# A change to a kernel

A Trainium2 kernel in raw Bass for eight cores. Each change is traced through the code before it is run; then its result is given, and at the end why.

## The inputs

From the reference program:

~~~python
D_MODEL = 2048
BATCH = 4
SEQ = 2048
DEPTH = 1
NORM_EPS = 1e-5
DILATED_CONFIGS = ((128, 1), (512, 4), (2048, 16))
N_ATTN_GROUPS = 3
ATTN_HEADS_PER_GROUP = 8
ATTN_HEAD_DIM = 128
ATTN_WIDTH = N_ATTN_GROUPS * ATTN_HEADS_PER_GROUP * ATTN_HEAD_DIM
ATTN_OUT_WIDTH = ATTN_HEADS_PER_GROUP * ATTN_HEAD_DIM
ATTN_BLOCK = 128
ROPE_DIMS = ATTN_HEAD_DIM // 4
ROPE_THETA = 500000.0
SSD_INNER = 2 * D_MODEL
SSD_HEAD_DIM = 64
SSD_HEADS = SSD_INNER // SSD_HEAD_DIM
SSD_GROUPS = 8
SSD_HEADS_PER_GROUP = SSD_HEADS // SSD_GROUPS
SSD_STATE = 128
SSD_CONV = 4
SSD_CHUNK = 128
SSD_CONV_CH = SSD_INNER + 2 * SSD_GROUPS * SSD_STATE
N_BRANCHES = 2
SPLIT_SIZES = (ATTN_WIDTH, ATTN_WIDTH, ATTN_WIDTH, ATTN_OUT_WIDTH, SSD_INNER, SSD_CONV_CH, SSD_HEADS, N_BRANCHES * D_MODEL)
D_IN_PROJ = sum(SPLIT_SIZES)
def setup_inputs(seed: int = 0) -> dict:
    key = jax.random.key(seed)
    ks = jax.random.split(key, 16)
    f32 = jnp.float32
    x = jax.random.normal(ks[0], (BATCH, SEQ, D_MODEL), f32)
    positions = (jnp.arange(SEQ, dtype=jnp.int32)[None, :]
                 + jax.random.randint(ks[1], (BATCH, 1), 0, 4096, dtype=jnp.int32))
    norm_w = 1.0 + 0.02 * jax.random.normal(ks[2], (DEPTH, D_MODEL), f32)
    w_in = jax.random.normal(ks[3], (DEPTH, D_MODEL, D_IN_PROJ), f32) * D_MODEL ** -0.5
    conv_w = jax.random.normal(ks[4], (DEPTH, SSD_CONV, SSD_CONV_CH), f32) * SSD_CONV ** -0.5
    conv_b = 0.02 * jax.random.normal(ks[5], (DEPTH, SSD_CONV_CH), f32)
    dt0 = jnp.exp(jax.random.uniform(ks[6], (DEPTH, SSD_HEADS), f32, math.log(1e-3), math.log(1e-1)))
    dt_bias = dt0 + jnp.log(-jnp.expm1(-dt0))
    a_log = jnp.log(jax.random.uniform(ks[7], (DEPTH, SSD_HEADS), f32, 1.0, 16.0))
    d_skip = 1.0 + 0.02 * jax.random.normal(ks[8], (DEPTH, SSD_HEADS), f32)
    ssd_norm_w = 1.0 + 0.02 * jax.random.normal(ks[9], (DEPTH, SSD_INNER), f32)
    w_attn_br = jax.random.normal(ks[10], (DEPTH, ATTN_OUT_WIDTH, D_MODEL), f32) * ATTN_OUT_WIDTH ** -0.5
    w_ssd_br = jax.random.normal(ks[11], (DEPTH, SSD_INNER, D_MODEL), f32) * SSD_INNER ** -0.5
    gate_b = 0.02 * jax.random.normal(ks[12], (DEPTH, N_BRANCHES, D_MODEL), f32)
    w_out = jax.random.normal(ks[13], (DEPTH, D_MODEL, D_MODEL), f32) * D_MODEL ** -0.5
    final_norm_w = 1.0 + 0.02 * jax.random.normal(ks[14], (D_MODEL,), f32)
    return {"x": x, "positions": positions, "norm_w": norm_w, "w_in": w_in, "conv_w": conv_w,
            "conv_b": conv_b, "dt_bias": dt_bias, "a_log": a_log, "d_skip": d_skip,
            "ssd_norm_w": ssd_norm_w, "w_attn_br": w_attn_br, "w_ssd_br": w_ssd_br,
            "gate_b": gate_b, "w_out": w_out, "final_norm_w": final_norm_w}
~~~

## The kernel

This version passes the check below. Parts that the changes do not touch are left out, as marked.

~~~python
import math
import numpy as np
import concourse.bass as bass
import concourse.mybir as mybir
from concourse.bass_utils import run_bass_kernel_spmd
F32 = mybir.dt.float32
BF16 = mybir.dt.bfloat16
I32 = mybir.dt.int32
AF = mybir.ActivationFunctionType
ALU = mybir.AluOpType
D = 2048
T = 2048
NB = T // 128
NO = 1024
KC = D // 128
EPS = 1e-5
DIL = (1, 4, 16)
QOFF, KOFF, VOFF, ZAOFF, ZSOFF, XBCOFF, DTOFF, GOFF = 0, 3072, 6144, 9216, 10240, 14336, 20480, 20544
# ... lines 19 to 26 stand in the diff
class Counts:
    def __init__(self, nc, known):
        self.nc = nc
        self.known = known
        self.sem = {}
        self.n = {}
        self.when = {}
# ... lines 34 to 38 left out
    def sig(self, name, *event, by=1):
        s = self.named(name)
        self.n[name] += by
        self.when[event] = (name, self.n[name])
        return s, by
    def at(self, *event):
        if self.known is None:
            return self.named("first_pass"), 1
        name, v = self.known[event]
        return self.named(name), v
class Mem:
    def __init__(self, nc):
# ... lines 51 to 57 stand in the diff
        self.cst_d = din("cst", [128, 1280])
# ... lines 59 to 64 stand in the diff
        self.YGT = nc.dram_tensor("YGT", [4096, NO], BF16, kind="Internal").ap()
        self.Gd = nc.dram_tensor("Gd", [4096, NO], BF16, kind="Internal").ap()
        def sb(name, shape, dt):
            return nc.alloc_sbuf_tensor(name, list(shape), dt)
        self.xnT = sb("xnT", [128, KC, T], BF16)
        self.W3 = [sb("wbf%d" % i, [128, 16, 256], BF16) for i in range(3)]
        self.cst = cst = sb("cst_s", [128, 1280], F32)
        self.cbf = cbf = sb("cbf", [128, 1024], BF16)
        self.stat = sb("stat", [128, 256], F32)
# ... lines 74 to 78 left out
        self.ident_f = cst[:, C_ID:C_ID + 128]
        self.U_f = cst[:, C_U:C_U + 128]
        self.SL_f = cst[:, C_SL:C_SL + 128]
        self.ident = cbf[:, C_ID:C_ID + 128]
# ... lines 83 to 90 stand in the diff
        self.Ctab = carve(40960, [128, T], F32)
        self.Stab = carve(49152, [128, T], F32)
        self.ra = carve(57344, [128, NO], F32)
        self.rb = carve(61440, [128, NO], F32)
        self.Sm = [carve(65536 + i * 2048, [128, 512], F32) for i in range(2)]
        self.P = [carve(69632 + i * 1024, [128, 512], BF16) for i in range(2)]
# ... lines 97 to 103 left out
        self.msk = carve(97280, [128, 640], F32)
        self.stt = [carve(99840 + i * 256, [128, 8, 8], F32) for i in range(2)]
        self.negm = [carve(100352 + i * 16, [128, 4], F32) for i in range(2)]
        self.mst = [carve(100384 + i * 256, [128, 8, 2, 4], F32) for i in range(2)]
        self.mx12 = [carve(100896 + i * 64, [128, 8, 2], F32) for i in range(2)]
        self.mm = [carve(101024 + i * 8, [128, 2], F32) for i in range(2)]
        self.ex = [carve(101040 + i * 24, [128, 3, 2], F32) for i in range(2)]
# ... lines 111 to 118 stand in the diff
        self.CT = [carve(24576 + i * 2048, [128, NO], BF16) for i in range(2)]
        self.z_tm = carve(28672, [128, 8, 512], BF16)
        self.ecs = carve(36864, [128, 8, 64], F32)
        self.wend = carve(38912, [128, 8, 64], F32)
# ... lines 123 to 135 left out
        self.st = [carve(69632 + i * 2048, [128, 512], F32) for i in range(2)]
# ... lines 137 to 165 left out
    def bank(self, i, n=1):
        return self.ps[:, i * 512:(i + n) * 512]
    def carve(self, off, shape, dt):
        n = 1
        for s_ in shape[1:]:
            n *= s_
        if dt == BF16:
            ap, nb = self.arena[:, off // 2: off // 2 + n], 2 * n
        else:
            ap, nb = self.arena[:, off // 2: off // 2 + 2 * n].bitcast(dt), 4 * n
        assert off + nb <= self.arena_b, (off, nb)
        if len(shape) == 3:
            ap = ap.rearrange("p (a b) -> p a b", a=shape[1])
        elif len(shape) == 4:
            ap = ap.rearrange("p (a b c) -> p a b c", a=shape[1], b=shape[2])
        return ap
def weight_tiles():
    out = []
    def w_in(label, *segs):
# ... lines 185 to 193 stand in the diff
    w_in(("dt",), (DTOFF, 64))
    for g in range(8):
        w_in(("b", g), (XBCOFF + 4096 + g * 128, 128))
        for wt in range(2):
            w_in(("x", g, wt), (XBCOFF + g * 512 + wt * 256, 256))
# ... lines 199 to 219 left out
def attn_units(hb, g):
    out = [("qk", "q", hb, g, ((ct, 1024, 2048),)) for ct in range(2)]
    if g == 2:
        out += [("qk", "k", hb, g, ((ct, lo, lo + 1024),)) for ct in range(2) for lo in (0, 1024)]
    else:
        lo = 512 if g == 1 else 896
        out.append(("qk", "k", hb, g, ((0, lo, 1024), (1, lo, 1024))))
# ... lines 227 to 241 stand in the diff
        for i in range(8):
            b = first[k + 1] + i
            slots[b].append(("s1", hb, g, i))
            slots[b + 1].append(("s2", hb, g, i))
            slots[b + 2].append(("s3", hb, g, i))
# ... lines 247 to 259 stand in the diff
        if runs and runs[-1][1] + runs[-1][2] == blk:
            runs[-1][2] += 1
        else:
            runs.append([bi, blk, 1])
# ... lines 264 to 286 left out
SLOT = {}
# ... lines 288 to 291 left out
def ssd_plan():
    out = []
    for g in range(9):
        if g < 8:
            units = [("conv", g, 4, 0), ("conv", g, 4, 1)] + [("conv", g, i, h) for i in range(4) for h in range(2)]
            units += [("conv", g, 5, 1), ("gate", 8 + g)] + [("z", g, wt, q) for q in range(2) for wt in range(2)]
        else:
            units = [("gate", p) for p in range(16, 32)]
# ... lines 300 to 345 left out
    for it in ATT + PLAN:
# ... lines 347 to 367 left out
def before(g, c, n=1):
    q = g * 8 + c - n
    return (q // 8, q % 8) if q >= 0 else None
def sp_program(SP, m, ev):
    def stage(n):
        if n >= len(WHALF):
            return
        i, h0 = WHALF[n]
# ... lines 376 to 387 stand in the diff
            _, hb, g, i = it
            k = step_no(hb, g)
            SP.wait_ge(*ev.at("exp", hb, g, 7))
            if g == 2:
                SP.dma_start(out=m.Std[hb, 1].rearrange("(p r) s -> p r s", r=16), in_=m.stt[k % 2][0:64, :, :].rearrange("p i (r s) -> p (i r) s", r=2),
                             ).then_inc(*ev.sig("stats_stored", "Std", hb, g, by=16))
            else:
                for n in range(2):
                    SP.dma_start(out=m.Std[hb, 0].rearrange("(n p r) s -> n p r s", n=2, r=4)[n], in_=m.stt[k % 2][:, n::2, 0:4],
                                 ).then_inc(*ev.sig("stats_stored", "Std", hb, g, by=16))
# ... lines 398 to 401 left out
                for d in range(2):
                    SP.dma_start(out=m.mst[hb % 2][:, :, d, :], in_=m.Std[hb, d].rearrange("(c p) s -> p c s", p=128),
                                 ).then_inc(*ev.sig("stats_landed", "mst", hb, by=16))
        elif it[0] == "s3" and it[2]:
# ... lines 406 to 408 left out
            if g == 2:
                SP.dma_start(out=m.Od[hb, 1].rearrange("(p r) e -> p r e", r=16)[:, 2 * i:2 * i + 2, :], in_=ob[0:64, :].rearrange("p (r e) -> p r e", r=2),
                             ).then_inc(*ev.sig("o_stored%d" % (i % 2), "Od", hb, g, i, by=16))
            else:
                SP.dma_start(out=m.Od[hb, 0].rearrange("(n p r) e -> n p r e", n=2, r=4)[i % 2, :, i // 2, :], in_=ob[:, 0:256],
                             ).then_inc(*ev.sig("o_stored%d" % (i % 2), "Od", hb, g, i, by=16))
        elif it[0] == "s3":
# ... lines 416 to 423 left out
            SP.dma_start(out=m.Om[i % 2], in_=m.Od[hb, :, i * 128:(i + 1) * 128, :].rearrange("d p e -> p d e"),
                         ).then_inc(*ev.sig("o_landed%d" % (i % 2), "Om", hb, i, by=16))
# ... lines 426 to 439 left out
        SP.dma_start(out=m.csb[q % 2].rearrange("p j l -> p (j l)"),
                     in_=m.CSd[c, g * 8:(g + 1) * 8, :].rearrange("j l -> (j l)").unsqueeze(0).to_broadcast([128, 1024]),
                     ).then_inc(*ev.sig("cs_landed%d" % (q % 2), "csb", g, c, by=16))
    for it in PLAN:
# ... lines 444 to 477 left out
    SP.dma_start(out=m.fnw_b, in_=m.fnw_d[:, :]).then_inc(*ev.sig("fnw_landed", "fnw", by=16))
    SP.dma_start(out=m.AT_sb, in_=m.ATd[:, :].rearrange("(k p) t -> p k t", p=128)).then_inc(*ev.sig("at_landed", "AT back", by=16))
    for q4 in range(4):
        SP.dma_start(out=m.YT_sb[:, q4 * 8:(q4 + 1) * 8, :], in_=m.YGT[q4 * 1024:(q4 + 1) * 1024, :].rearrange("(k p) t -> p k t", p=128),
                     ).then_inc(*ev.sig("yt_landed%d" % q4, "YT", q4, by=16))
    for dp in range(8):
        for n in range(4 * dp + 2, 4 * dp + 6):
            stage(n)
        for ct in range(2):
# ... lines 487 to 490 left out
            for gi in range(2):
                SP.dma_start(out=m.gsb[dt % 2][:, gi, :], in_=m.Gd[gi * D + dt * 128:gi * D + (dt + 1) * 128, :],
                             ).then_inc(*ev.sig("gates_landed%d" % (dt % 2), "gsb", dt, by=16))
    SP.wait_ge(*ev.at("proj", "ab", 7, 1))
    for tb in range(8):
        if tb >= 2:
            SP.wait_ge(*ev.at("o scaled", tb - 2))
        SP.dma_start(out=m.xres[tb % 2], in_=m.x[(T - NO) + tb * 128:(T - NO) + (tb + 1) * 128, :],
                     ).then_inc(*ev.sig("x_landed%d" % (tb % 2), "xres", tb, by=16))
        if tb >= 1:
            SP.wait_ge(*ev.at("o scaled", tb - 1))
            SP.dma_start(out=m.out[(tb - 1) * 128:tb * 128, :], in_=m.obuf).then_inc(*ev.sig("out_stored", "out", tb - 1, by=16))
    SP.wait_ge(*ev.at("o scaled", 7))
    SP.dma_start(out=m.out[7 * 128:8 * 128, :], in_=m.obuf).then_inc(*ev.sig("out_stored", "out", 7, by=16))
    SP.wait_ge(*ev.at("out", 7))
def pe_program(PE, m, ev):
    bank = m.bank
    free = {}
    def wait_bank(*banks):
        for b in banks:
            if b in free:
                PE.wait_ge(*ev.at(*free.pop(b)))
    def proj(key, wb, nkc, ct, rhs, b0, tiles, first=True, last=True, koff=0):
# ... lines 514 to 518 left out
    def tile(label):
        i = WI[label]
        if i in WLAST:
            PE.wait_ge(*ev.at("cast", WLAST[i]))
# ... lines 523 to 543 stand in the diff
            wait_bank(b0, b0 + 1)
            for j, (ct, lo, hi) in enumerate(parts):
                cuts = [(t0, min(t0 + 512, hi)) for t0 in range(lo, hi, 512)]
                for kc in range(KC):
# ... lines 548 to 552 left out
        elif kind == "v":
# ... lines 554 to 558 left out
            for bi, blk in enumerate(sub):
                t0 = blk // nbr + d * 128 * (blk % nbr)
# ... lines 561 to 565 left out
        elif kind == "za":
            _, hb, q = it
            wb = tile(("za", hb))
            b0 = 2 * SLOT[it]
            wait_bank(b0, b0 + 1)
            for ci in range(4):
                t0 = 1024 + (q * 4 + ci) * 128
# ... lines 573 to 609 left out
        elif kind == "s2":
            _, hb, g, i = it
            nq = 128 if g < 2 else 64
            psb = bank(5).bitcast(BF16)
# ... lines 614 to 634 left out
        elif kind == "s5":
            _, hb, g, i = it
            psb = bank(7).bitcast(BF16)
# ... lines 638 to 643 left out
    for it in PLAN:
        kind = it[0]
# ... lines 646 to 666 left out
        elif kind == "z":
# ... lines 668 to 671 left out
            for ci in range(4):
                t0 = 1024 + (q * 4 + ci) * 128
# ... lines 674 to 700 left out
        elif kind == "tr":
            _, g, i, h = it
            src = silu_dst(m, g, i, h)
            psb = bank(4).bitcast(BF16)
# ... lines 705 to 760 left out
    for tb in range(8):
        wait_bank(4)
        PE.wait_ge(*ev.at("diag", tb))
        PE.matmul(out=bank(4)[:, 0:128], lhsT=m.ones_f[:, :], rhs=m.diag, start=True, stop=True).then_inc(*ev.sig("rs_spread", "rs mm", tb))
        free[4] = ("rs_bc", tb)
# ... lines 766 to 787 left out
    for tb in range(8):
        b0 = 4 * (tb % 2)
        wait_bank(*range(b0, b0 + 4))
        for n in range(4):
# ... lines 792 to 794 left out
            for kc in range(KC):
                ins = PE.matmul(out=bank(b0 + n), lhsT=m.mT[:, kc, tb * 128:(tb + 1) * 128], rhs=m.Wo_sb[:, kc, n * 512:(n + 1) * 512],
                                start=(kc == 0), stop=(kc == KC - 1))
        ins.then_inc(*ev.sig("projected", "proj", "o", tb))
        for b in range(b0, b0 + 4):
            free[b] = ("res", tb)
# ... lines 801 to 821 stand in the diff
            if k >= 2 and it is [x for x in QKS if x[2:4] == (hb, g)][0]:
                A.wait_ge(*ev.at("score", (k - 2) // 3, 2 - (k - 2) % 3, 7))
            for j, (ct, lo, hi) in enumerate(parts):
                src = bank(2 * SLOT[it] + j, 2 - j)[64:128, 0:hi - lo]
                ins = A.activation(out=qk_dst(m, name, g, k, ct, lo, hi)[64:128], in_=src.rearrange("p (n r) -> p r n", r=d), func=AF.Copy)
            ins.then_inc(*ev.sig("qk_copied", "qk copy", *it[1:]))
# ... lines 828 to 842 left out
        elif kind == "gate":
# ... lines 844 to 847 left out
            A.activation(out=m.gst, in_=bank(2 * SLOT[it], 2), func=AF.Sigmoid, bias=cst[:, C_GB + gi * 16 + dtile:C_GB + gi * 16 + dtile + 1]).then_inc(*ev.sig("gate_done", "gate", p))
        elif kind == "s1":
# ... lines 850 to 857 left out
            for ln in range(len(lanes(g))):
                col = stat_col(g, ln, 1)
                ins = A.activation(out=m.P[i % 2][0:nq, ln * nk:(ln + 1) * nk], in_=m.Sm[i % 2][0:nq, ln * nk:(ln + 1) * nk], func=AF.Exp, scale=SCALE,
                                   bias=m.negm[i % 2][0:nq, ln:ln + 1], accum_out=m.stt[k % 2][0:nq, i, col:col + 1])
# ... lines 862 to 890 left out
    A.activation(out=m.Aneg, in_=cst[:, C_ALOG:C_ALOG + 64], func=AF.Exp).then_inc(*ev.sig("a_exp", "A exp"))
    A.wait_ge(*ev.at("dt folded"))
    A.activation(out=m.dtmp, in_=m.dtmp, func=AF.Exp).then_inc(*ev.sig("dt_exp", "dt exp"))
    A.wait_ge(*ev.at("dt exp"))
    A.activation(out=m.dtmp, in_=m.dtmp, func=AF.Ln, bias=1.0).then_inc(*ev.sig("dt_log", "dt log"))
    def flat(ap):
        return ap.rearrange("p c h -> p (c h)")
    for it in PLAN:
        kind = it[0]
        if kind == "conv":
            _, g, i, h = it
            k = CONVS.index(it)
            xr, cti, b0 = m.xraw[h], conv_ch(g, i), 2 * SLOT[it]
# ... lines 904 to 922 left out
            A.activation(out=m.cacc[k % 2], in_=bank(b0, 2), func=AF.Identity, scale=cst[:, C_CW + cti * 4 + 3:C_CW + cti * 4 + 4],
                         bias=cst[:, C_CB + cti:C_CB + cti + 1]).then_inc(*ev.sig("conv_begun", "conv copied", g, i, h))
# ... lines 925 to 939 left out
        elif kind == "tr" and (it[2] == 4 or it[3] == 1):
            _, g, i, h = it
            if i < 4:
                dst = m.xs2[g % 2][:, :, i * 128:(i + 1) * 128]
# ... lines 944 to 947 left out
            elif h == 0:
                dst = m.BH
                if g:
                    A.wait_ge(*ev.at("hist mm", g - 1, 3))
            else:
                dst = m.B2[g % 2]
# ... lines 954 to 988 left out
        elif kind == "gate":
# ... lines 990 to 994 left out
            A.activation(out=m.gst, in_=bank(2 * SLOT[it], 2), func=AF.Sigmoid, bias=cst[:, C_GB + gi * 16 + dtile:C_GB + gi * 16 + dtile + 1]).then_inc(*ev.sig("gate_done", "gate", p))
# ... lines 996 to 1003 left out
    A.wait_ge(*ev.at("y mean"))
    A.activation(out=ssum, in_=ssum, func=AF.Sqrt).then_inc(*ev.sig("y_root", "y root"))
    A.wait_ge(*ev.at("Gd", 31))
    A.wait_ge(*ev.at("YGT", 7, 7))
    for tb in range(8):
        A.wait_ge(*ev.at("rs mm", tb))
        A.activation(out=m.rs_bc[:, tb * 128:(tb + 1) * 128], in_=bank(4)[:, 0:128], func=AF.Copy).then_inc(*ev.sig("rs_spread_out", "rs_bc", tb))
    ss2 = m.stat[:, 48:49]
    for tb in range(8):
# ... lines 1013 to 1015 left out
        A.activation(out=m.obuf, in_=m.xres[tb % 2], func=AF.Square, accum_out=ss2).then_inc(*ev.sig("o_squared", "o squared", tb))
        A.wait_ge(*ev.at("o mean", tb))
        A.activation(out=ss2, in_=ss2, func=AF.Sqrt).then_inc(*ev.sig("o_root", "o root", tb))
def dve_program(V, m, ev):
    bank, cst = m.bank, m.cst
    def cast(i):
# ... lines 1022 to 1025 left out
        for n in (WLAST[i] - 1, WLAST[i]):
            h0 = WHALF[n][1]
            V.wait_ge(*ev.at("wst", n))
            sc = cst[:, C_NS + r0 + h0:C_NS + r0 + h0 + 8]
            V.tensor_tensor(out=wb[:, h0:h0 + 8, :], in0=m.WST[n % 2], in1=sc.unsqueeze(2).to_broadcast([128, 8, 256]),
                            op=ALU.mult).then_inc(*ev.sig("weights_cast", "cast", n))
# ... lines 1032 to 1089 stand in the diff
                w, o = hi - lo, j * 512
                src = bank(2 * SLOT[("qk",) + key] + j, 2 - j)[:, 0:w]
                V.tensor_tensor(out=m.ra[0:64, o:o + w], in0=src[0:64], in1=m.Ctab[0:64, lo:hi], op=ALU.mult)
                V.tensor_tensor(out=m.rb[0:32, o:o + w], in0=src[32:64], in1=m.Stab[0:32, lo:hi], op=ALU.mult)
                ins = V.tensor_tensor(out=m.rb[32:64, o:o + w], in0=src[0:32], in1=m.Stab[32:64, lo:hi], op=ALU.mult)
            ins.then_inc(*ev.sig("rope_products", "turned", *key))
            V.wait_ge(*ev.at("turned", *key))
            if k >= 2 and ("qk",) + key == [x for x in QKS if x[2:4] == (hb, g)][0]:
                V.wait_ge(*ev.at("score", (k - 2) // 3, 2 - (k - 2) % 3, 7))
            V.wait_ge(*ev.at("qk copy", *key))
# ... lines 1100 to 1103 left out
            ins.then_inc(*ev.sig("roped", "roped", *key))
        elif kind == "s1":
            _, hb, g, i = it
            _, _, nq, (c0, c1) = blocks(g, i)
            k, nk, ls = step_no(hb, g), c1 - c0, lanes(g)
            V.wait_ge(*ev.at("score", hb, g, i))
            n = S1S.index((hb, g, i))
            if n >= 2:
                V.wait_ge(*ev.at("exp", *S1S[n - 2]))
            if i == 0 and k >= 2:
                V.wait_ge(*(ev.at("Std", (k - 2) // 3, 2 - (k - 2) % 3) if (k - 2) % 3 < 2 else ev.at("weights", (k - 2) // 3, 7)))
            n = len(ls)
            V.tensor_tensor(out=m.Sm[i % 2][0:nq, 0:n * nk].rearrange("p (l k) -> p l k", l=n), in0=bank(4)[0:nq, 0:n * nk].rearrange("p (l k) -> p l k", l=n),
                            in1=m.msk[0:nq, c0:c1].unsqueeze(1).to_broadcast([nq, n, nk]), op=ALU.add).then_inc(*ev.sig("score_out", "score out", hb, g, i))
            V.wait_ge(*ev.at("score out", hb, g, i))
            if g == 2:
                dst = m.stt[k % 2][0:64, i, :].rearrange("p (r s) -> p r s", r=2)[:, :, 0:2]
                src = m.Sm[i % 2][0:64, :].rearrange("p (r h k) -> p r h k", r=2, h=2)
            else:
                dst, src = m.stt[k % 2][:, i, 0:2], m.Sm[i % 2].rearrange("p (h k) -> p h k", h=2)
            V.tensor_reduce(out=dst, in_=src, axis=mybir.AxisListType.X, op=ALU.max).then_inc(*ev.sig("score_max", "score max", hb, g, i))
            V.wait_ge(*ev.at("score max", hb, g, i))
            if g == 2:
                src = m.stt[k % 2][0:64, i, :].rearrange("p (r s) -> p r s", r=2)[:, :, 0:2]
                dst = m.negm[i % 2][0:64, 0:4].rearrange("p (r s) -> p r s", r=2)
            else:
                src, dst = m.stt[k % 2][:, i, 0:2], m.negm[i % 2][:, 0:2]
            V.tensor_scalar(out=dst, in0=src, scalar1=-SCALE, scalar2=None, op0=ALU.mult).then_inc(*ev.sig("max_negated", "negm", hb, g, i))
        elif kind == "s2" and it[2] == 0:
# ... lines 1133 to 1144 left out
            V.tensor_tensor(out=ex[:, 1:3, :], in0=mst[:, i, :, 0:2], in1=mm.unsqueeze(1).to_broadcast([128, 2, 2]), op=ALU.subtract).then_inc(*ev.sig("max_gaps", "max gaps", hb, i))
        elif kind == "s3" and it[2] == 0:
# ... lines 1147 to 1150 left out
            V.tensor_tensor(out=dn[:, 1:3, :], in0=ex[:, 1:3, :], in1=mst[:, i, :, 2:4], op=ALU.mult).then_inc(*ev.sig("dens_scaled", "dens", hb, i))
            V.wait_ge(*ev.at("dens", hb, i))
            V.tensor_reduce(out=rc, in_=dn.rearrange("p g h -> p h g"), axis=mybir.AxisListType.X, op=ALU.add).then_inc(*ev.sig("den_sum", "den", hb, i))
# ... lines 1154 to 1181 left out
    V.tensor_scalar(out=m.Aneg, in0=m.Aneg, scalar1=-1.0, scalar2=None, op0=ALU.mult).then_inc(*ev.sig("a_neg", "Aneg"))
    for c8 in range(2):
        V.wait_ge(*ev.at("proj", "dt", c8))
        V.tensor_tensor(out=m.dx[:, c8 * 8:(c8 + 1) * 8, :], in0=bank(2 * SLOT["dt", c8]).rearrange("p (c h) -> p c h", c=8),
                        in1=cst[:, C_DTB:C_DTB + 64].unsqueeze(1).to_broadcast([128, 8, 64]), op=ALU.add).then_inc(*ev.sig("dt_biased", "dt biased", c8))
    V.wait_ge(*ev.at("dt biased", 1))
    V.tensor_scalar(out=m.dmax, in0=m.dx, scalar1=0.0, scalar2=None, op0=ALU.max).then_inc(*ev.sig("dt_max", "dt max"))
    V.wait_ge(*ev.at("dt max"))
    V.scalar_tensor_tensor(out=m.dtmp, in0=m.dmax, scalar=-2.0, in1=m.dx, op0=ALU.mult, op1=ALU.add).then_inc(*ev.sig("dt_folded", "dt folded"))
    V.wait_ge(*ev.at("dt log"))
    V.tensor_tensor(out=m.dt, in0=m.dtmp, in1=m.dmax, op=ALU.add).then_inc(*ev.sig("dt_done", "dt"))
    V.wait_ge(*ev.at("dt"))
    V.wait_ge(*ev.at("Aneg"))
    V.tensor_tensor(out=m.da, in0=m.dt, in1=m.Aneg.unsqueeze(1).to_broadcast([128, 16, 64]), op=ALU.mult).then_inc(*ev.sig("da_done", "da"))
# ... lines 1196 to 1203 left out
        V.tensor_tensor(out=csb, in0=csb, in1=m.cs[:, c, g * 8:(g + 1) * 8].unsqueeze(2).to_broadcast([128, 8, 128]), op=ALU.min).then_inc(*ev.sig("segments_capped", "capped", g, c))
    for it in PLAN:
        kind = it[0]
# ... lines 1207 to 1282 left out
        elif kind == "f3" and it[2] < 7:
            _, g, c = it
            st, g8 = m.st[g % 2], slice(g * 8, (g + 1) * 8)
# ... lines 1286 to 1292 left out
    V.tensor_reduce(out=ssum, in_=m.sq.rearrange("p (g c) -> p c g", g=8), axis=mybir.AxisListType.X, op=ALU.add).then_inc(*ev.sig("y_sums", "y sums"))
    V.wait_ge(*ev.at("y sums"))
    V.tensor_scalar(out=ssum, in0=ssum, scalar1=1.0 / 4096, scalar2=EPS, op0=ALU.mult, op1=ALU.add).then_inc(*ev.sig("y_mean", "y mean"))
    V.wait_ge(*ev.at("y root"))
    V.reciprocal(out=ssum, in_=ssum).then_inc(*ev.sig("y_rs", "y rs"))
# ... lines 1298 to 1301 left out
    for tb in range(8):
        if tb:
            V.wait_ge(*ev.at("rs mm", tb - 1))
        V.tensor_scalar(out=m.diag, in0=m.ident_f, scalar1=ssum[:, tb:tb + 1], scalar2=None, op0=ALU.mult).then_inc(*ev.sig("rs_diag", "diag", tb))
# ... lines 1306 to 1310 left out
    for dp in range(8):
        for ct in range(2):
# ... lines 1313 to 1316 left out
            V.tensor_tensor(out=m.u2[ct], in0=bank(2 * ct, 2), in1=m.rs_bc, op=ALU.mult).then_inc(*ev.sig("y_scaled", "u2", dt))
# ... lines 1318 to 1320 left out
        for ct in range(2):
# ... lines 1322 to 1326 left out
            V.tensor_tensor(out=m.u1, in0=bank(2 * SLOT["ab", dp, ct], 2), in1=m.gsb[dt % 2][:, 0, :], op=ALU.mult).then_inc(*ev.sig("attn_merge", "u1", dt))
    ss2 = m.stat[:, 48:49]
    V.wait_ge(*ev.at("fnw"))
    for tb in range(8):
        xr = m.xres[tb % 2]
        V.wait_ge(*ev.at("proj", "o", tb))
        V.wait_ge(*ev.at("xres", tb))
        V.tensor_tensor(out=xr, in0=bank(4 * (tb % 2), 4), in1=xr, op=ALU.add).then_inc(*ev.sig("residual_added", "res", tb))
        V.wait_ge(*ev.at("o squared", tb))
        V.tensor_scalar(out=ss2, in0=ss2, scalar1=1.0 / D, scalar2=EPS, op0=ALU.mult, op1=ALU.add).then_inc(*ev.sig("o_mean", "o mean", tb))
        V.wait_ge(*ev.at("o root", tb))
        V.reciprocal(out=ss2, in_=ss2).then_inc(*ev.sig("o_rs", "o rs", tb))
        V.wait_ge(*ev.at("o rs", tb))
        V.scalar_tensor_tensor(out=m.obuf, in0=xr, scalar=ss2, in1=m.fnw_b, op0=ALU.mult, op1=ALU.mult).then_inc(*ev.sig("o_scaled", "o scaled", tb))
def pool_program(P, m, ev):
    cst = m.cst
    def w_dma(i):
        if i in WLAST:
            return
        if i >= 3:
            P.wait_ge(*ev.at(*WLASTUSE[i - 3]))
        P.dma_start(out=m.W3[i % 3][:, 0:WT[i][3], 0:WCOLS[i]], in_=wt_src(m, i)).then_inc(*ev.sig("tile_landed%d" % (i % 3), "wbf", i, by=16))
    def store_state(g, c):
        q = g * 8 + c
        P.wait_ge(*(ev.at("state", g, c - 1) if c else ev.at("hist", g, 3)))
        if q >= 2:
# ... lines 1353 to 1358 stand in the diff
            w_dma(FIRST[it] + 2)
        if it[0] == "f1":
            _, g, c = it
            if c == 0:
                store_state(g, 0)
                P.wait_ge(*ev.at("tm", g, 3, 1))
            if before(g, c):
                P.wait_ge(*ev.at("skip added", *before(g, c)))
            else:
                P.wait_ge(*ev.at("CSd"))
            P.tensor_tensor(out=m.t2.rearrange("p (j q) -> p j q", j=8), in0=m.xs2[g % 2][:, c, :].rearrange("p (j q) -> p j q", j=8),
                            in1=cst[:, C_DSK + g * 8:C_DSK + g * 8 + 8].unsqueeze(2).to_broadcast([128, 8, 64]), op=ALU.mult).then_inc(*ev.sig("x_skip", "skip", g, c))
        elif it[0] == "f3" and it[2] < 7:
            store_state(it[1], it[2] + 1)
    for dp in range(8):
        w_dma(WI["ab", dp])
        for ct in range(2):
            dt = dp * 2 + ct
            P.wait_ge(*ev.at("u2", dt))
            P.wait_ge(*ev.at("gsb", dt))
            P.tensor_tensor(out=m.u2[ct], in0=m.u2[ct], in1=m.gsb[dt % 2][:, 1, :], op=ALU.mult).then_inc(*ev.sig("y_merge", "u2g", dt))
        for ct in range(2):
            dt = dp * 2 + ct
            P.wait_ge(*ev.at("u1", dt))
            P.wait_ge(*ev.at("u2g", dt))
            P.tensor_tensor(out=m.mT[:, dt, :], in0=m.u1, in1=m.u2[ct], op=ALU.add).then_inc(*ev.sig("merged_sum", "merged", dt))
    P.wait_ge(*ev.at("proj", "sb", 7, 1))
    for n in range(8):
        P.dma_start(out=m.Wo_sb[:, :, n * 256:(n + 1) * 256], in_=m.w_o_d[:, n * 256:(n + 1) * 256].rearrange("(k p) c -> p k c", p=128),
                    ).then_inc(*ev.sig("wo_landed%d" % n, "wo", n, by=16))
# ... lines 1389 to 1394 left out
    elif _it[0] in ("za", "gate"):
# ... lines 1396 to 1410 left out
    ev = Counts(nc, known)
# ... lines 1412 to 1427 left out
    return np.ascontiguousarray(np.concatenate(parts), dtype=f32)
def host_inputs(inputs, core, wt):
# ... lines 1430 to 1433 left out
    pc = np.zeros((T,), dtype=np.int32)
    if h == 1:
        xc[:] = inputs["x"][b]
        pc[:] = inputs["positions"][b]
    else:
# ... lines 1439 to 1445 stand in the diff
    c = np.zeros((128, 1280), dtype=f32)
    idx = np.arange(128)
# ... lines 1448 to 1455 stand in the diff
    msk[:, 128:256] = np.where(idx[None, :] <= idx[:, None], 0.0, NEG)
    msk[:, 256:512] = msk[:, 0:256]
# ... lines 1458 to 1468 stand in the diff
    c[:, 913:961] = inputs["conv_b"][0].reshape(48, 128).T
    c[:, 961:993] = inputs["ssd_norm_w"][0].reshape(32, 128).T
    c[:, 1024:1088] = inputs["dt_bias"][0][None, :]
    c[:, 1088:1152] = inputs["a_log"][0][None, :]
# ... lines 1473 to 1476 left out
def kernel(**inputs):
    inputs = {k: np.asarray(v) for k, v in inputs.items()}
# ... lines 1479 to 1487 left out
~~~

## The check

Each version is built for the chip and then run in the instruction-level simulator with its race detector on. The run must end, and the outputs must be finite and agree with the reference within bounds. A version can fail by a data race, a semaphore race, a deadlock, NaN or inf, wrong values, a read of memory that it has not written, or a refusal by the build. The simulator fills memory that was never written with NaN and refuses most reads of bytes that still belong to an earlier tile.

## Change 1, to the kernel above

~~~diff
--- before.py
+++ after.py
@@ -19,8 +19,8 @@
 NEG = -1e9
 TWO_PI = 2.0 * math.pi
 SCALE = 128.0 ** -0.5
-C_ID, C_U, C_SL, C_SIGN = 0, 128, 256, 384
-C_NWT, C_INVF, C_GB, C_CW, C_CB = 672, 688, 689, 721, 913
+C_ID, C_U, C_SL = 0, 128, 256
+C_INVF, C_GB, C_CW, C_CB = 688, 689, 721, 913
 C_NS = 961
 C_FLAG = 1218
 C_DTB, C_ALOG, C_DSK = 1024, 1088, 1152
@@ -51,7 +51,8 @@
         def din(name, shape, dt=F32):
             return nc.dram_tensor(name, list(shape), dt, kind="ExternalInput").ap()
         self.x = din("x", [T, D])
-        self.pos_d = din("pos", [64, T], I32)
+        self.pos_d = din("pos", [128, 256], I32)
+        self.nw_d = din("nw", [1, D])
         self.msk_d = din("msk", [128, 640])
         self.wt_d = din("wt", [WTOTAL])
         self.w_o_d = din("w_o", [D, D])
@@ -59,6 +60,7 @@
         self.fnw_d = din("fnw", [128, D])
         self.out = nc.dram_tensor("out", [NO, D], F32, kind="ExternalOutput").ap()
         self.ATd = nc.dram_tensor("ATd", [1024, NO], BF16, kind="Internal").ap()
+        self.Tbd = nc.dram_tensor("Tbd", [128, 3, 256], F32, kind="Internal").ap()
         self.Od = nc.dram_tensor("Od", [4, 2, NO, 256], F32, kind="Internal").ap()
         self.Std = nc.dram_tensor("Std", [4, 2, NO, 4], F32, kind="Internal").ap()
         self.CSd = nc.dram_tensor("CSd", [8, 64, 128], F32, kind="Internal").ap()
@@ -83,8 +85,13 @@
         self.U_b = cbf[:, C_U:C_U + 128]
         self.SL_b = cbf[:, C_SL:C_SL + 128]
         carve = self.carve
-        self.xin = [carve(i * 8192, [128, D], F32) for i in range(2)]
-        self.xsb = [carve(16384 + i * 4096, [128, D], BF16) for i in range(2)]
+        self.xin = [carve(o, [128, D], F32) for o in (16384, 32768, 65536, 86016)]
+        self.xsb = [carve(o, [128, D], BF16) for o in (4096, 73728, 109568)]
+        self.nw_b = carve(101376, [128, D], F32)
+        self.turns = carve(57344, [128, 3, 256], F32)
+        self.tpos = carve(60416, [128, 256], F32)
+        self.tf = carve(61440, [128, 2, 256], F32)
+        self.ti = carve(63488, [128, 2, 256], F32)
         self.Qp = [carve(i * 4096, [128, 2, NO], BF16) for i in range(2)]
         self.Kp = [carve(8192 + i * 8192, [128, 2, T], BF16) for i in range(2)]
         self.Vt = [carve(24576 + i * 8192, [128, 16, 256], BF16) for i in range(2)]
@@ -111,8 +118,6 @@
         self.dn = [carve(101088 + i * 24, [128, 3, 2], F32) for i in range(2)]
         self.rc = [carve(101136 + i * 8, [128, 2], F32) for i in range(2)]
         self.wa = [carve(101152 + i * 24, [128, 3, 2], F32) for i in range(2)]
-        self.angf = carve(57344, [128, T], F32)
-        self.angi = carve(77824, [128, T], F32)
         self.xs2 = [carve(i * 8192, [128, 8, 512], BF16) for i in range(2)]
         self.B2 = [carve(16384 + i * 2048, [128, 8, 128], BF16) for i in range(2)]
         self.BT = [carve(20480 + i * 2048, [128, NO], BF16) for i in range(2)]
@@ -185,9 +190,13 @@
         out.append((label, "w_in", 0, 16, segs, None))
     for hb in range(4):
         for g in (2, 1, 0):
-            for name, off in (("q", QOFF), ("v", VOFF), ("k", KOFF)):
+            first = (hb, g) == (0, 2)
+            if first:
+                w_in(("za", 0), (ZAOFF, 256))
+                w_in(("za", 1), (ZAOFF + 256, 256))
+            for name, off in (("q", QOFF), ("k", KOFF), ("v", VOFF)) if first else (("q", QOFF), ("v", VOFF), ("k", KOFF)):
                 w_in((name, hb, g), (off + g * 1024 + hb * 256, 256))
-            if g == (1 if hb < 3 else 0):
+            if (hb, g) in ((2, 1), (3, 0)):
                 w_in(("za", hb), (ZAOFF + hb * 256, 256))
     for p in range(8):
         w_in(("gate", p), (GOFF + p * 128, 128))
@@ -227,15 +236,50 @@
         out += [("qk", "k", hb, g, ((ct, 1024, 2048),)) for ct in range(2)]
     blks = {2: list(range(16)), 1: [r * 4 + n for r in range(4) for n in (1, 2, 3)], 0: list(range(7, 16))}[g]
     out = out[:2] + [("v", hb, g, tuple(blks[b4:b4 + 4])) for b4 in range(0, len(blks), 4)] + out[2:]
-    if g == 1 and hb < 3:
+    if (hb, g) == (2, 1):
         out += [("za", hb, 0), ("za", hb, 1)]
+    return out
+XORD = list(range(8, 16)) + list(range(8))
+def first_step():
+    def x(kinds, n):
+        return [("x" + k, n) for k in kinds]
+    qk = attn_units(0, 2)
+    za = [("za", hb, q) for hb in range(2) for q in range(2)]
+    q, k, v = qk[:2], qk[-4:], qk[2:-4]
+    klo = [("qk", "k", 0, 2, ((0, lo, lo + 512), (1, lo, lo + 512))) for lo in (0, 512)]
+    units = [za[0], za[1], za[2], za[3], q[0], q[1], k[1], k[3]] + klo + v
+    out = x("qrt", 0) + x("qrt", 1) + x("qe", 2)[:1] + x("e", 0) + x("rt", 2) + x("q", 3) + x("e", 1) + x("rt", 3) + x("e", 2) + x("e", 3)
+    out += x("qr", 4) + [za[0]] + x("t", 4) + x("qrt", 5) + x("q", 6) + x("e", 4) + x("rt", 6) + x("q", 7) + x("e", 5) + x("rt", 7) + x("e", 6) + x("e", 7)
+    out += [za[1]]
+    prev = []
+    for u, ns in ((za[2], (8,)), (za[3], (9,)), (q[0], (10,)), (q[1], (11,)), (k[1], (12, 13)), (k[3], (14, 15))):
+        for n in ns:
+            out += x("q", n)
+            if prev:
+                out += x("e", prev.pop(0))
+            out += x("r", n)
+        for p in prev:
+            out += x("e", p)
+        out.append(u)
+        for n in ns:
+            out += x("t", n)
+        prev = list(ns)
+        if u[0] == "qk":
+            out.append(("rope",) + u[1:])
+    for p in prev:
+        out += x("e", p)
+    for u in klo + v:
+        out.append(u)
+        if u[0] == "qk":
+            out.append(("rope",) + u[1:])
     return out
 def attn_plan():
     steps = [(hb, g) for hb in range(4) for g in (2, 1, 0)]
     slots, first = [], []
     for st in steps:
         first.append(len(slots))
-        slots += [[u] for u in attn_units(*st)]
+        if st != (0, 2):
+            slots += [[u] for u in attn_units(*st)]
     first.append(len(slots))
     slots += [[u] for u in [("za", 3, 0), ("za", 3, 1)] + [("gate", p) for p in range(8)] + [("dt", 0), ("dt", 1)]]
     for k, (hb, g) in enumerate(steps):
@@ -247,13 +291,14 @@
             if g == 0:
                 slots[b + 3].append(("s4", hb, g, i))
                 slots[b + 4].append(("s5", hb, g, i))
-    out = []
+    out = first_step()
     for sl in slots:
         out.append(sl[0])
         out += sorted(sl[1:], key=lambda it: it[0])
         if sl[0][0] == "qk":
             out.append(("rope",) + sl[0][1:])
     return out
+X_NEEDED = {("za", 0, 0): 3, ("za", 0, 1): 7, ("qk", "k", 0, 2, ((0, 0, 512), (1, 0, 512))): 11, ("qk", "k", 0, 2, ((0, 512, 1024), (1, 512, 1024))): 15}
 def v_runs(sub):
     runs = []
     for bi, blk in enumerate(sub):
@@ -376,12 +421,22 @@
         if n >= 2:
             SP.wait_ge(*ev.at("cast", n - 2))
         SP.dma_start(out=m.WST[n % 2], in_=wt_src(m, i)[:, h0:h0 + 8, :]).then_inc(*ev.sig("weights_landed%d" % (n % 2), "wst", n, by=16))
+    SP.dma_start(out=m.tpos.bitcast(I32), in_=m.pos_d[:, :]).then_inc(*ev.sig("pos_landed", "pos", by=16))
+    SP.dma_start(out=m.xin[0], in_=m.x[XORD[0] * 128:(XORD[0] + 1) * 128, :]).then_inc(*ev.sig("x_landed0", "xin", 0, by=16))
     SP.dma_start(out=m.cst[:, :], in_=m.cst_d[:, :]).then_inc(*ev.sig("const_landed", "cst", by=16))
-    SP.dma_start(out=m.angi.bitcast(I32)[0:64, :], in_=m.pos_d[:, :]).then_inc(*ev.sig("pos_landed", "pos", by=16))
-    for tb in range(NB):
-        if tb >= 2:
-            SP.wait_ge(*ev.at("x scaled", tb - 2))
-        SP.dma_start(out=m.xin[tb % 2], in_=m.x[tb * 128:(tb + 1) * 128, :]).then_inc(*ev.sig("x_landed%d" % (tb % 2), "xin", tb, by=16))
+    SP.dma_start(out=m.nw_b, in_=m.nw_d[:, :].to_broadcast([128, D])).then_inc(*ev.sig("nw_landed", "nw", by=16))
+    for n in range(1, NB):
+        if n >= 4:
+            SP.wait_ge(*ev.at("x scaled", n - 4))
+        SP.dma_start(out=m.xin[n % 4], in_=m.x[XORD[n] * 128:(XORD[n] + 1) * 128, :]).then_inc(*ev.sig("x_landed%d" % (n % 4), "xin", n, by=16))
+        if n == 4:
+            SP.wait_ge(*ev.at("turned tables"))
+            SP.dma_start(out=m.Tbd[:, :, :], in_=m.turns).then_inc(*ev.sig("tables_stored", "Tbd", by=16))
+        if n == 6:
+            SP.wait_ge(*ev.at("Tbd"))
+            SP.wait_ge(*ev.at("tables set"))
+            for dst, j in ((m.Ctab[0:16, :], 0), (m.Ctab[32:48, :], 0), (m.Stab[0:16, :], 1), (m.Stab[32:48, :], 2)):
+                SP.dma_start(out=dst.rearrange("f (c j) -> f c j", c=8), in_=m.Tbd[:, j, :].rearrange("(c f) j -> f c j", c=8)).then_inc(*ev.sig("tables_landed", "tables", by=16))
     SP.dma_start(out=m.msk, in_=m.msk_d[:, :]).then_inc(*ev.sig("masks_landed", "msk", by=16))
     for it in ATT:
         if it[0] == "s2" and it[2] and it[3] == 7:
@@ -523,21 +578,20 @@
         else:
             PE.wait_ge(*ev.at("wbf", i))
         return m.W3[i % 3]
-    for tb in range(NB):
-        pb = 4 + 2 * (tb % 2)
-        psb = bank(pb, 2).bitcast(BF16)
-        PE.wait_ge(*ev.at("x scaled", tb))
-        wait_bank(pb)
-        for j in range(KC):
-            ins = PE.transpose(out=psb[:, j * 128:(j + 1) * 128], in_=m.xsb[tb % 2][:, j * 128:(j + 1) * 128], identity=m.ident)
-        ins.then_inc(*ev.sig("x_transposed", "xT", tb))
-        free[pb] = ("xnT", tb)
-    PE.wait_ge(*ev.at("xnT", NB - 1))
-    free[4] = free[5] = ("xnT", NB - 2)
-    free[6] = free[7] = ("xnT", NB - 1)
     for it in ATT:
         kind = it[0]
-        if kind == "qk":
+        if it in X_NEEDED:
+            PE.wait_ge(*ev.at("xnT", X_NEEDED[it]))
+        if kind == "xt":
+            n = it[1]
+            pb = 4 + 2 * (n % 2)
+            PE.wait_ge(*ev.at("x scaled", n))
+            wait_bank(pb)
+            for j in range(KC):
+                ins = PE.transpose(out=bank(pb, 2).bitcast(BF16)[:, j * 128:(j + 1) * 128], in_=m.xsb[n % 3][:, j * 128:(j + 1) * 128], identity=m.ident)
+            ins.then_inc(*ev.sig("x_transposed", "xT", n))
+            free[pb] = free[pb + 1] = ("xnT", n)
+        elif kind == "qk":
             _, name, hb, g, parts = it
             wb = tile((name, hb, g))
             b0 = 2 * SLOT[it]
@@ -801,21 +855,29 @@
 def act_program(A, m, ev):
     bank, cst = m.bank, m.cst
     A.wait_ge(*ev.at("cst"))
-    for tb in range(NB):
-        A.wait_ge(*ev.at("xin", tb))
-        if tb >= 2:
-            A.wait_ge(*ev.at("xT", tb - 2))
-        A.activation(out=m.xsb[tb % 2], in_=m.xin[tb % 2], func=AF.Square, accum_out=m.stat[:, tb:tb + 1]).then_inc(*ev.sig("x_squared", "x squared", tb))
-        rs = m.stat[:, 16 + tb:17 + tb]
-        A.wait_ge(*ev.at("x mean", tb))
-        A.activation(out=rs, in_=rs, func=AF.Sqrt).then_inc(*ev.sig("x_root", "x root", tb))
-    for which, dst in (("sin", m.Stab[0:64, :]), ("cos", m.Ctab[0:64, :])):
-        A.wait_ge(*ev.at("angle", which))
-        A.activation(out=dst, in_=dst, func=AF.Sin, scale=6.283184, bias=3.141592).then_inc(*ev.sig("rope_tables", "table", which))
-    A.wait_ge(*ev.at("xT", NB - 1))
+    A.wait_ge(*ev.at("angle"))
+    A.activation(out=m.turns[:, 0, :], in_=m.tf[:, 0, :], func=AF.Sin, scale=6.283184, bias=3.141592).then_inc(*ev.sig("table_sin", "cos"))
+    A.activation(out=m.turns[:, 2, :], in_=m.tf[:, 1, :], func=AF.Sin, scale=6.283184, bias=3.141592).then_inc(*ev.sig("table_sin", "sin"))
     for it in ATT:
         kind = it[0]
-        if kind == "qk":
+        if kind == "xq":
+            n = it[1]
+            A.wait_ge(*ev.at("xin", n))
+            if n >= 3:
+                A.wait_ge(*ev.at("xT", n - 3))
+            A.activation(out=m.xsb[n % 3], in_=m.xin[n % 4], func=AF.Square, accum_out=m.stat[:, n:n + 1]).then_inc(*ev.sig("x_squared", "x squared", n))
+        elif kind == "xr":
+            n = it[1]
+            rs = m.stat[:, 16 + n:17 + n]
+            A.wait_ge(*ev.at("x mean", n))
+            A.activation(out=rs, in_=rs, func=AF.Sqrt).then_inc(*ev.sig("x_root", "x root", n))
+        elif kind == "xe":
+            n = it[1]
+            t0 = XORD[n] * 128
+            A.wait_ge(*ev.at("xT", n))
+            A.activation(out=m.xnT[:, :, t0:t0 + 128], in_=bank(4 + 2 * (n % 2), 2).bitcast(BF16).rearrange("p (k t) -> p k t", k=KC),
+                         func=AF.Copy).then_inc(*ev.sig("x_normed", "xnT", n))
+        elif kind == "qk":
             _, name, hb, g, parts = it
             d, k = DIL[g], step_no(hb, g)
             A.wait_ge(*ev.at("proj", *it))
@@ -1032,58 +1094,48 @@
     V.wait_ge(*ev.at("cst"))
     V.tensor_copy(out=m.cbf[:, 0:384], in_=cst[:, 0:384])
     V.memset(m.ones_f[:, :], 1.0)
-    def table_step(n):
-        ang, kf, ti = m.Ctab[0:64, :], m.angf[0:64, :], m.angi.bitcast(I32)[0:64, :]
-        V.wait_ge(*(ev.at("ang", n - 1) if n else ev.at("pos")))
-        if n == 0:
-            ins = V.tensor_copy(out=ang, in_=ti)
-        elif n == 1:
-            ins = V.tensor_scalar(out=ang, in0=ang, scalar1=cst[0:64, C_INVF:C_INVF + 1], scalar2=1.0 / TWO_PI, op0=ALU.mult, op1=ALU.mult)
-        else:
-            dst, shift, j = (m.Stab[0:64, :], 0.0, n - 2) if n < 9 else (m.Ctab[0:64, :], 0.25, n - 9)
-            if j == 0:
-                ins = V.tensor_scalar(out=dst, in0=ang, scalar1=shift, scalar2=None, op0=ALU.add)
-            elif j == 1:
-                ins = V.tensor_copy(out=ti, in_=dst)
-            elif j == 2:
-                ins = V.tensor_copy(out=kf, in_=ti)
-            elif j == 3:
-                ins = V.tensor_tensor(out=dst, in0=dst, in1=kf, op=ALU.subtract)
-            elif j == 4:
-                ins = V.tensor_scalar(out=kf, in0=dst, scalar1=0.0, scalar2=None, op0=ALU.is_lt)
-            elif j == 5:
-                ins = V.tensor_tensor(out=dst, in0=dst, in1=kf, op=ALU.add)
-            else:
-                ins = V.scalar_tensor_tensor(out=dst, in0=dst, scalar=1.0, in1=dst, op0=ALU.is_ge, op1=ALU.subtract)
+    V.memset(m.Ctab[0:64, :], 1.0)
+    V.memset(m.Stab[0:64, :], 0.0).then_inc(*ev.sig("tables_set", "tables set"))
+    ti = m.ti.bitcast(I32)
+    def turned(ins, n):
         ins.then_inc(*ev.sig("angles", "ang", n))
-        if n in (8, 15):
-            ev.when["angle", "sin" if n == 8 else "cos"] = ev.when["ang", n]
-    nwT = cst[:, C_NWT:C_NWT + KC]
-    for tb in range(NB):
-        ssc, rs = m.stat[:, tb:tb + 1], m.stat[:, 16 + tb:17 + tb]
-        V.wait_ge(*ev.at("x squared", tb))
-        V.tensor_scalar(out=rs, in0=ssc, scalar1=1.0 / D, scalar2=EPS, op0=ALU.mult, op1=ALU.add).then_inc(*ev.sig("x_mean", "x mean", tb))
-        V.wait_ge(*ev.at("x root", tb))
-        V.reciprocal(out=rs, in_=rs).then_inc(*ev.sig("x_rs", "x rs", tb))
-        V.wait_ge(*ev.at("x rs", tb))
-        V.tensor_scalar(out=m.xsb[tb % 2], in0=m.xin[tb % 2], scalar1=rs, scalar2=None, op0=ALU.mult).then_inc(*ev.sig("x_scaled", "x scaled", tb))
-        V.wait_ge(*ev.at("xT", tb))
-        V.tensor_tensor(out=m.xnT[:, :, tb * 128:(tb + 1) * 128], in0=bank(4 + 2 * (tb % 2), 2).bitcast(BF16).rearrange("p (k t) -> p k t", k=KC),
-                        in1=nwT.unsqueeze(2).to_broadcast([128, KC, 128]), op=ALU.mult).then_inc(*ev.sig("x_normed", "xnT", tb))
-        table_step(tb)
-    V.wait_ge(*ev.at("table", "sin"))
-    V.tensor_scalar(out=m.Stab[0:64, :], in0=m.Stab[0:64, :], scalar1=cst[0:64, C_SIGN:C_SIGN + 1], scalar2=None, op0=ALU.mult).then_inc(*ev.sig("sine_signed", "sine"))
-    V.wait_ge(*ev.at("sine"))
-    V.wait_ge(*ev.at("table", "cos"))
-    V.wait_ge(*ev.at("msk"))
+        V.wait_ge(*ev.at("ang", n))
+    V.wait_ge(*ev.at("pos"))
+    turned(V.tensor_copy(out=m.tf[:, 0, :], in_=m.tpos.bitcast(I32)), 0)
+    turned(V.tensor_scalar(out=m.tf[:, 1, :], in0=m.tf[:, 0, :], scalar1=cst[:, C_INVF:C_INVF + 1], scalar2=1.0 / TWO_PI, op0=ALU.mult, op1=ALU.mult), 1)
+    turned(V.tensor_scalar(out=m.tf[:, 0, :], in0=m.tf[:, 1, :], scalar1=0.25, scalar2=None, op0=ALU.add), 2)
+    turned(V.tensor_copy(out=ti, in_=m.tf), 3)
+    turned(V.tensor_copy(out=m.turns[:, 0:2, :], in_=ti), 4)
+    turned(V.tensor_tensor(out=m.tf, in0=m.tf, in1=m.turns[:, 0:2, :], op=ALU.subtract), 5)
+    turned(V.tensor_scalar(out=m.turns[:, 0:2, :], in0=m.tf, scalar1=0.0, scalar2=None, op0=ALU.is_lt), 6)
+    turned(V.tensor_tensor(out=m.tf, in0=m.tf, in1=m.turns[:, 0:2, :], op=ALU.add), 7)
+    V.scalar_tensor_tensor(out=m.tf, in0=m.tf, scalar=1.0, in1=m.tf, op0=ALU.is_ge, op1=ALU.subtract).then_inc(*ev.sig("angles", "angle"))
+    V.wait_ge(*ev.at("sin"))
+    V.tensor_scalar(out=m.turns[:, 1, :], in0=m.turns[:, 2, :], scalar1=-1.0, scalar2=None, op0=ALU.mult).then_inc(*ev.sig("tables_turned", "turned tables"))
+    V.wait_ge(*ev.at("nw"))
     for it in ATT:
         kind = it[0]
-        if kind == "rope":
+        if kind == "xq":
+            n = it[1]
+            V.wait_ge(*ev.at("x squared", n))
+            V.tensor_scalar(out=m.stat[:, 16 + n:17 + n], in0=m.stat[:, n:n + 1], scalar1=1.0 / D, scalar2=EPS, op0=ALU.mult, op1=ALU.add).then_inc(*ev.sig("x_mean", "x mean", n))
+        elif kind == "xr":
+            n = it[1]
+            rs = m.stat[:, 16 + n:17 + n]
+            V.wait_ge(*ev.at("x root", n))
+            V.reciprocal(out=rs, in_=rs).then_inc(*ev.sig("x_rs", "x rs", n))
+            V.wait_ge(*ev.at("x rs", n))
+            V.scalar_tensor_tensor(out=m.xsb[n % 3], in0=m.xin[n % 4], scalar=rs, in1=m.nw_b, op0=ALU.mult, op1=ALU.mult).then_inc(*ev.sig("x_scaled", "x scaled", n))
+        elif kind == "rope":
             _, name, hb, g, parts = it
             d, k = DIL[g], step_no(hb, g)
             key = it[1:]
             V.wait_ge(*ev.at("proj", "qk", *key))
             n = QKS.index(("qk",) + key)
+            if n == 0:
+                V.wait_ge(*ev.at("tables"))
+                V.wait_ge(*ev.at("Tbd"))
+                V.wait_ge(*ev.at("msk"))
             if n:
                 V.wait_ge(*ev.at("roped", *QKS[n - 1][1:]))
             for j, (ct, lo, hi) in enumerate(parts):
@@ -1353,6 +1405,8 @@
             P.wait_ge(*ev.at("yo", *before(g, c, 2)))
         P.tensor_copy(out=m.st_bf[q % 2], in_=m.st[g % 2]).then_inc(*ev.sig("state_cast", "st_bf", g, c))
     for i in range(WI["dt",] + 3):
+        if i in (1, 2):
+            P.wait_ge(*ev.at("xin", 2 * i + 3))
         w_dma(i)
     for it in PLAN:
         if it in FIRST:
@@ -1439,7 +1493,8 @@
         xc[T - NO:] = inputs["x"][b, 0:NO]
         pc[T - NO:] = inputs["positions"][b, 0:NO]
     m["x"] = xc
-    m["pos"] = np.ascontiguousarray(np.broadcast_to(pc[None, :], (64, T)), dtype=np.int32)
+    m["pos"] = np.ascontiguousarray(np.broadcast_to(pc.reshape(8, 1, 256), (8, 16, 256)).reshape(128, 256), dtype=np.int32)
+    m["nw"] = np.ascontiguousarray(inputs["norm_w"][0][None, :], dtype=f32)
     m["wt"] = wt
     m["w_o"] = np.ascontiguousarray(inputs["w_out"][0], dtype=f32)
     m["fnw"] = np.ascontiguousarray(np.broadcast_to(inputs["final_norm_w"][None, :], (128, D)), dtype=f32)
@@ -1448,8 +1503,6 @@
     c[:, 0:128] = np.eye(128, dtype=f32)
     c[:, 128:256] = (idx[:, None] <= idx[None, :]).astype(f32)
     c[:, 256:384] = (idx[:, None] > idx[None, :]).astype(f32)
-    c[0:32, 384] = -1.0
-    c[32:64, 384] = 1.0
     msk = np.zeros((128, 640), dtype=f32)
     hist = 0.0 if h == 1 else NEG
     msk[:, 0:128] = np.where(idx[None, :] >= idx[:, None], 0.0, NEG)
@@ -1458,11 +1511,9 @@
     msk[:, 256:384] = np.where(idx[None, :] >= idx[:, None], hist, NEG)
     msk[0:64, 512:640] = np.where(idx[None, :] <= idx[0:64, None] + 64, np.where(idx[None, :] < 64, hist, 0.0), NEG)
     m["msk"] = msk
-    c[:, 672:688] = inputs["norm_w"][0].reshape(KC, 128).T
     half = 16
     invf = (500000.0 ** (-np.arange(half, dtype=np.float64) / half)).astype(f32)
-    c[0:16, 688] = invf
-    c[32:48, 688] = invf
+    c[:, 688] = np.tile(invf, 8)
     c[:, 689:721] = inputs["gate_b"][0].reshape(2 * 16, 128).T
     cw = inputs["conv_w"][0]
     c[:, 721:913] = cw.T.reshape(48, 128, 4).transpose(1, 0, 2).reshape(128, 192)
~~~

### Trace

1. The diff, in order.
 - Constants: `C_SIGN` and `C_NWT` go; `C_INVF` stays at column 688.
 - DRAM: `pos_d` becomes [128, 256]; `nw_d` [1, D] and `Tbd` [128, 3, 256] are new.
 - Arena: `xin` has four slots, `xsb` three; `nw_b`, `turns`, `tpos`, `tf`, `ti` are new; `angf`, `angi` go.
 - `weight_tiles`: za 0 and za 1 move to the front, and the order of (0, 2) becomes q, k, v.
 - Plan: `first_step()` mixes "xq", "xr", "xt", "xe" items with za, qk, rope and v items; `X_NEEDED` is new.
 - SP: order of the loads, the `Tbd` round trip, four table DMAs; the `msk` load follows the x loop.
 - PE, ACT, DVE: the x phase moves into the `ATT` walk; angles are computed on 128 partitions.
 - Pool: two waits on `xin` before weight tiles 1 and 2.
 - Host: `pos`, `nw`, `cst` columns.

2. Arena bytes. `xin`: 16384–24576, 32768–40960, 65536–73728, 86016–94208. `xsb`: 4096–8192, 73728–77824, 109568–113664. `nw_b`: 101376–109568. `turns`: 57344–60416; `tpos` to 61440; `tf` to 63488; `ti` to 65536. No two of these overlap. `Ctab`/`Stab` fill 40960–57344. `wa` ends at 101152 + 48 = 101200, below `nw_b`. Step (0, 2) uses `Qp[0]` 0–4096, `Kp[0]` 8192–16384 and `Vt[0]` 24576–32768, clear of the x buffers. Lines 97 to 103, with the za buffer, and the arena length are left out, so those two stay open.

3. Table values. Partition 16c + f holds positions c·256 + j and `invf[f]`, by `np.tile(invf, 8)`. `tf[:, 1]` is the angle in turns, `tf[:, 0]` the same plus 0.25. After the fold, `is_ge` then `subtract` leaves −frac, and `Sin(-2πf + π)` is sin(2πf). So `turns` 0 is cos, 2 is sin, 1 is −sin. `Stab[0:16]` takes 1 and `Stab[32:48]` takes 2, matching the removed sign column of −1 then +1. Rows 16–31 and 48–63 had a zero frequency, so the memsets to 1.0 and 0.0 give the same numbers. "(c f) j -> f c j" inverts the host layout. The values agree.

4. Order in the table work. Does each DVE step see its predecessor? The Trainium skill's VectorE page warns that its DRAIN does not make a same-engine read-after-write safe; `turned` waits on each "ang" event, which covers it. ACT waits "angle", value 9 of that semaphore. DVE waits "sin", the second count, before writing `turns[:, 1, :]`; SP waits "turned tables" before storing. The read-back waits "Tbd" and "tables set". The four table DMAs share one semaphore, but the wait takes their full sum. Closed.

5. Weight tiles. Tiles 0 to 4 are za 0, za 1, q, k, v; tile 3 reuses slot 0 after za 0's last use, and the plan uses them in that order. Pool waits `xin` 5 before tile 1 and `xin` 7 before tile 2. `xin` 7 needs "x scaled" 3, which comes in the plan before any use of tile 1 (`za[2]`, after x 8 is scaled). No cycle here.

6. PSUM for x. Tile n uses banks 4 + 2(n % 2) and the next; `free` gets ("xnT", n) on both, and `wait_bank(pb)` takes it back two tiles later. "xe" of n precedes "xt" of n + 2: for n = 0, "e" 0 precedes `x("rt", 2)`. In the loop, "e" 9 precedes "t" 10 and "e" 10 precedes "t" 11. `xsb` has three slots and "xq" waits "xT" of n − 3. Closed for the trips run.

7. Now the waits on SP's stream. SP issues, for n = 1 to 15, `SP.wait_ge(*ev.at("x scaled", n - 4))` from n = 4 on. n = 4 needs tile 0 scaled, n = 10 needs 6, n = 14 needs 10, n = 15 needs 11. Only after that loop, at function indentation, stands `SP.dma_start(out=m.msk, ...)`, which raises `masks_landed`. So "msk" cannot arrive before "x scaled" 11.

8. Who scales tile 11? DVE, at the plan item ("xr", 11). The pairs are (za[2], 8), (za[3], 9), (q[0], 10), (q[1], 11), (k[1], 12 13), (k[3], 14 15). The q[0] trip appends: xq 10, xe 9, xr 10, q[0], xt 10, then ("rope",) + q[0], because `u[0] == "qk"`. The q[1] trip follows: xq 11, xe 10, xr 11, q[1], xt 11, rope. DVE therefore meets the rope of q[0] before both items of tile 11.

9. What does that rope wait for? `n = QKS.index(("qk",) + key)`, and `if n == 0:` waits "tables", "Tbd" and "msk". QKS's definition is left out; its uses select the first qk unit of a step, and q[0] is the first qk item of the first step, so n is 0. "tables" is issued at SP's n = 6 and arrives. "msk" needs SP past n = 15, which needs "x scaled" 11.

10. Could another path scale tile 11 or send `msk` earlier? The only `ev.sig("x_scaled", ...)` stands in DVE's "xr" branch, and the only `msk` load is the line after SP's loop. DVE is one in-order stream, so it cannot reach ("xr", 11) while held in the rope. SP stands at n = 15 waiting for tile 11; DVE stands at rope q[0] waiting for `msk`. In the removed code the tile loop ran to the end before the "msk" wait, so this cycle is new.

11. Weighing. The values, the table ordering and the banks traced hold. The za buffer's bytes are unseen. The cycle SP → "x scaled" 11 → DVE → "msk" → SP is fixed by program order and met on every schedule, about two thirds through the x phase. The forecast is that the kernel stops there, with ACT and PE soon starving behind DVE.

Verdict before the run: it deadlocks (chance of passing: 4 in 100).

### Result

The version deadlocked.

~~~text
DeadlockException: Deadlock detected!
simulate(): machine quiescent with 5 timeline(s) still parked — deadlock:
  Core 0: SP waits for DVE, DVE waits for SP.
  Core 0: SP is stuck at I-80 (EventSemaphore, just before kernel.py:431): x_scaled (Sem107) is 11 and must be >= 12. DVE I-23362 (TensorScalarPtr, kernel.py:1128) would add 1, but comes 12 instructions after I-23350, where DVE is stuck; 4 more instructions would add to it.
  Core 0: DVE is stuck at I-23350 (EventSemaphore, just before kernel.py:1144): masks_landed (Sem112) is 0 and must be >= 16. SP I-82 (DMACopy, kernel.py:440) would add 16, but comes 2 instructions after I-80, where SP is stuck.
  Core 0: PE is stuck at I-1296 (EventSemaphore, just before kernel.py:591): x_scaled (Sem107) is 11 and must be >= 12. DVE I-23362 (TensorScalarPtr, kernel.py:1128) would add 1, but comes 12 instructions after I-23350, where DVE is stuck; 4 more instructions would add to it.
  Core 0: ACT is stuck at I-19509 (EventSemaphore, just before kernel.py:873): x_mean (Sem214) is 11 and must be >= 12. DVE I-23358 (TensorScalarPtr, kernel.py:1121) would add 1, but comes 8 instructions after I-23350, where DVE is stuck; 4 more instructions would add to it.
  Core 0: PL is stuck at I-28341 (EventSemaphore, just before kernel.py:1400): projected (Sem143) is 6 and must be >= 10. PE I-1348 (Matmult, kernel.py:603) would add 1, but comes 52 instructions after I-1296, where PE is stuck; 315 more instructions would add to it.
~~~

## Trying a fix

Steps 7 to 10 found this fault: SP, parked on `x_scaled` 12, is tile 11's wait at n = 15; DVE, parked on `masks_landed` 16, is the rope of q[0]. A repair must issue the `msk` load before SP's first tile wait; its own bytes, 97280–99840, are then free.

~~~diff
--- before.py
+++ after.py
@@ -426,4 +426,5 @@
     SP.dma_start(out=m.cst[:, :], in_=m.cst_d[:, :]).then_inc(*ev.sig("const_landed", "cst", by=16))
     SP.dma_start(out=m.nw_b, in_=m.nw_d[:, :].to_broadcast([128, D])).then_inc(*ev.sig("nw_landed", "nw", by=16))
+    SP.dma_start(out=m.msk, in_=m.msk_d[:, :]).then_inc(*ev.sig("masks_landed", "msk", by=16))
     for n in range(1, NB):
         if n >= 4:
@@ -438,5 +439,4 @@
             for dst, j in ((m.Ctab[0:16, :], 0), (m.Ctab[32:48, :], 0), (m.Stab[0:16, :], 1), (m.Stab[32:48, :], 2)):
                 SP.dma_start(out=dst.rearrange("f (c j) -> f c j", c=8), in_=m.Tbd[:, j, :].rearrange("(c f) j -> f c j", c=8)).then_inc(*ev.sig("tables_landed", "tables", by=16))
-    SP.dma_start(out=m.msk, in_=m.msk_d[:, :]).then_inc(*ev.sig("masks_landed", "msk", by=16))
     for it in ATT:
         if it[0] == "s2" and it[2] and it[3] == 7:
~~~

The `msk` load now follows no wait on SP, so the rope of q[0] can pass and DVE can reach tile 11. Its bytes lie between `xin[3]`, ending at 94208, and `nw_b`, starting at 101376, and its semaphore still counts one load. What remains open lies behind the deadlock: the za buffer's bytes, the slots of the new units, and `qk_dst` for the halved k pieces. These are left out and keep the chance below certainty. Chance of passing: 82 in 100.

The patched version passed the check.

The run confirms that nothing behind the deadlock fails the check; the patched version was not run on a chip. The patch cures the cycle and keeps the interleaving, but queues the masks ahead of x tiles 1 to 15. "A repair must issue the `msk` load before SP's first tile wait" is false: anywhere before the wait of n = 15 breaks the cycle, and so would leaving the load in place and moving DVE's "msk" wait behind its item ("xr", 11), ahead of the first use of the masks. That bytes 97280–99840 are free rests partly on left-out lines 97 to 103.

## Why change 1 failed

Two in-order streams deadlock when each waits for something that stands later in the other. The rule comes from the code. Before the change the `msk` load already stood behind SP's whole x loop, but DVE scaled all sixteen tiles in its own loop before it waited for "msk", so the order was harmless.

A chip would hang as well (not run): the Trainium skill's hang page lists an unsatisfiable set of semaphore waits as a usual kernel-level cause.

The trace in hindsight. The forecast was right, and steps 7 to 10 decided it. Step 3's "the same numbers" is close rather than exact, since the old zero-frequency sine rows came from sin(3.141592), about 6.5e-7, and not 0. Step 9 inferred from its uses that `QKS` lists q[0] first, since the definition is left out; DVE's stop at the masks wait confirms that n was 0 there. Step 2 left the za buffer's bytes and the arena length open; the pass of the patched version settles both for the simulator, since the patch changes neither. Step 5's finding of no cycle through Pool's `xin` waits fits too: Pool had passed them and was parked on `projected`, which PE would raise. The trace named no second fault, and the patched version showed none.

To carry over. When a prologue loop is interleaved into an engine's item stream, take each wait that formerly followed the whole loop and check that its producer is not issued behind loop trips which need later items of that same stream.
